# A change to a kernel

A Trainium2 kernel in raw Bass. Each change is traced through the code before it is run; then its result is given, and at the end why.

## The inputs

From the reference program:

~~~python
D_MODEL = 1024
BATCH = 1
SEQ = 128
DEPTH = 2
DEC_BATCH = 1
DEC_SEQ = 256
PAST_LEN = 128
GRID_W = 64
N_ATTN_LAYERS = (DEPTH + 1) // 2
N_FOURIER_LAYERS = DEPTH // 2
HEAD_DIM = 64
ATTN_WIDTH = D_MODEL // 2
N_HEADS = ATTN_WIDTH // HEAD_DIM
N_KV_HEADS = N_HEADS // 4
KV_GROUPS = N_HEADS // N_KV_HEADS
KV_WIDTH = N_KV_HEADS * HEAD_DIM
WINDOW = 128
Q_BLOCK = 128
POOL_WINDOWS = (2, 4, 8, 16)
POOL_GROUPS = len(POOL_WINDOWS)
POOL_WIDTH = D_MODEL // 2
POOL_GROUP_DIM = POOL_WIDTH // POOL_GROUPS
MIX_IN_A = ATTN_WIDTH + 2 * KV_WIDTH + POOL_WIDTH
MIX_OUT_A = ATTN_WIDTH + POOL_WIDTH
FOURIER_GROUPS = 4
FOURIER_WIDTH = D_MODEL
FOURIER_GROUP_DIM = FOURIER_WIDTH // FOURIER_GROUPS
N_EXPERT_GROUPS = 4
EXPERTS_PER_GROUP = 4
N_EXPERTS = N_EXPERT_GROUPS * EXPERTS_PER_GROUP
TOP_K = 2
D_EXPERT = D_MODEL // 2
ROPE_THETA = 10000.0
EPS = 1e-6
NEG = -1e30
kernel_name = "hybrid_dit_window_pool_fourier_hmoe_step"
~~~

## The kernel

This version passes the check below. Parts that the changes do not touch are left out, as marked.

~~~python
from contextlib import ExitStack
import concourse.bass as bass
# ... lines 3 to 8 stand in the diff
ACT = mybir.ActivationFunctionType
AX = mybir.AxisListType
P = 128
D = 1024
KT = D // P
L = 2
SEQ = 128
DEC = 256
TOK = SEQ + DEC
NT = TOK // P
PAST = 128
HD = 64
NH = 8
NKV = 2
AW = NH * HD
KVW = NKV * HD
PW = 512
NPG = 4
# ... lines 27 to 35 left out
FD = D // FG
HALF = 512
BLK = 64
PAIRS = 2 * TOK
NPAIR = NE // 2
NOV = (PAIRS - NE) // BLK
NTHR = -(-TOK // BLK) - 1
# ... lines 43 to 47 left out
SLOT = KT * HALF
ADA_C = 6 * D // HALF
# ... lines 50 to 55 left out
def constant_columns():
# ... lines 57 to 63 left out
    rows = {
        "iota": np.arange(2 * BLK),
        "eps": [EPS],
        "desc": np.arange(NG, 0, -1),
        "limit": BLK * np.arange(1, NTHR + 1),
        "tri": (np.arange(NE)[None, :] < np.arange(NE)[:, None]).astype(float).ravel(),
        "jrow": np.arange(NOV),
        "first": BLK * np.arange(NE),
        "shift": BLK * NE - BLK - BLK * np.arange(NE),
# ... lines 73 to 109 left out
def fourier_columns():
# ... lines 111 to 123 left out
    def dft(n, scale):
        a = 2 * np.pi * (np.outer(np.arange(n), np.arange(n)) % n) / n
        return np.cos(a) * scale, np.sin(a) * scale
# ... lines 127 to 139 left out
class Turns:
# ... lines 141 to 143 left out
        self.last = {}
        self.of = {}
    def fill(self, key, who, bank=None):
        if bank is None:
# ... lines 148 to 150 left out
        before = None
        if bank in self.last:
            _, _, who0, k0, _ = self.of[self.last[bank]]
            assert k0 is not None
            before = (who0, k0)
        self.of[key] = [bank, self.filled, who, None, before]
        self.last[bank] = key
# ... lines 158 to 160 left out
        self.of[key][3] = self.emptied[who]
# ... lines 162 to 166 left out
        self.last = {}
def plan():
# ... lines 169 to 188 left out
    def project(l):
        for hh in range(2):
            for i in range(NT):
                t.add(("out", l, hh, i), "dve")
                if (hh, i) == (1, 1):
# ... lines 194 to 294 left out
def build(nc, x_prompt, x_sample, cache_k, cache_v, ada_w,
# ... lines 296 to 301 left out
    ada_items = [cols(ada_w[l], HALF * n, HALF * (n + 1)) for l, n in ADA]
# ... lines 303 to 306 left out
    halves = lambda w: [cols(w, 0, HALF), cols(w, HALF, D)]
# ... lines 308 to 319 left out
        for end, at in ((4, 0), (18, N_WIN + 3), (20, N_WOUT + 2), (22, N_MIX1), (24, N_FOUT + 2)):
# ... lines 321 to 323 left out
    R_MIX, R_FFN, R_CCTX, R_C, R_PS = 0, L * KT, 2 * L * KT, 2 * L * KT + KT, 2 * L * KT + 2 * KT
# ... lines 325 to 327 left out
    with ctx:
        def sb(name, shape, dt=F32):
            return ctx.enter_context(nc.sbuf_tensor(name, shape, dt))
        def sem(name):
            return ctx.enter_context(nc.semaphore(name))
        ring = sb("ring", [P, NS, SLOT])
        x = sb("x", [P, NT, D])
        h = sb("h", [P, NT, D])
        T = sb("T", [P, KT, TOK])
        Z = sb("Z", [P, 7424])
        gate_b = sb("gate_b", [P, 2, D])
        special = sb("special", [P, max(N_ATT, N_FOUR)])
        cst = sb("cst", [P, N_CONST])
        before_bf, ones_bf = (sb(f"{k}_bf", [P, P], BF16)[:, :] for k in ("before", "ones"))
        Ms = sb("Ms", [P, NT + 1, NE], BF16)
        ada_row = sb("ada_row", [P, 2, HALF])
        rows = sb("rows", [N_ROWS, P])
        rows_silu = sb("rows_silu", [N_ROWS, P])
        brows = sb("brows", [N_BROWS, P])
        colv = sb("colv", [P, N_ROWS])
        bcol = sb("bcol", [P, N_BROWS])
        cond = sb("cond", [P, KT, 32])
        mcol = sb("mcol", [P, L, 6, KT, 2])
        router_w = sb("router_w", [P, L, KT, 32])
        router_b = sb("router_b", [P, L, NG + NE])
        sink_in = sb("sink_in", [P, NH])
        sink = sb("sink", [P, NH])
        qk_gain = sb("qk_gain", [P, 2, HD])
        pool_ws = sb("pool_ws", [P, NPG, P])
        ckT_in = sb("ckT_in", [P, KVW])
        cv = sb("cv", [P, KVW])
        stat = sb("stat", [P, 2, NT])
        z = Z[:, 0:NT * ZW].rearrange("p (t n) -> p t n", t=NT)
        at = NT * ZW
        qT = Z[:, at:at + 4 * TOK].rearrange("p (c n) -> p c n", c=4)
        at += 4 * TOK
        kT = Z[:, at:at + TOK + PAST]
        at += TOK + PAST
        PT = Z[:, at:at + 4 * TOK].rearrange("p (b n) -> p b n", b=4)
        at += 4 * TOK
        small = sb("small", [P, 160])
        ssq, rsq = small[:, 96:126], small[:, 128:158]
        PC = sb("PC", [P, NH, P])
# ... lines 371 to 373 left out
        PL = hflat[:, 0:NH * TOK].rearrange("p (h n) -> p h n", h=NH)
        N_BAND = ATT["band_ctx"][0]
        PB = special[:, N_BAND:N_BAND + 6 * TOK].rearrange("p (h n) -> p h n", h=6)
        assert N_BAND + 6 * TOK <= N_ATT
        def heads(i, a, b):
# ... lines 379 to 381 left out
            return PB[:, a:b, :] if b <= 6 else z[:, a - 6:b - 6, 0:TOK]
        def stats(i, half):
            at = 32 * i + 4 * half
            return [small[:, at + 8 * k:at + 8 * k + 4] for k in range(4)]
        sq = hflat[:, 0:NT * QKW].rearrange("p (t n) -> p t n", t=NT)
        rot0 = hflat[:, 0:QKW]
        rot1 = PT.rearrange("p b n -> p (b n)")[:, 0:QKW]
        qk = hflat[:, QKW:(1 + NT) * QKW].rearrange("p (t n) -> p t n", t=NT)
        uT = hflat.rearrange("p (c n) -> p c n", c=KT)
        VW = 2 * FH + 1
        v = Z[:, 0:NT * FG * VW].rearrange("p (t g n) -> p t g n", t=NT, g=FG)
        at = 0
        def zone(n):
            nonlocal at
            at += n
            return Z[:, at - n:at]
        at = 0
        B2 = 2 * BLK
        xT = zone(2 * KT * B2).rearrange("p (b k s) -> p b k s", b=2, k=KT)
# ... lines 401 to 414 stand in the diff
        rat = [0]
        def rtile(*shape):
            n = int(np.prod(shape))
            a = rt[:, rat[0]:rat[0] + n]
            rat[0] += n
            if len(shape) == 1:
                return a
            names = "abcd"[:len(shape)]
            return a.rearrange(f"p ({' '.join(names)}) -> p {' '.join(names)}",
                               **{k: s for k, s in zip(names[:-1], shape[:-1])})
        lg = rtile(NT, NG + NE)
        mg, sg, pg, ml, se, p1 = (rtile(NT) for _ in range(6))
        dg, eg, og, sc4, le, de, ee, o1, o2, le2 = (rtile(NT, 4) for _ in range(10))
        prod = rtile(NT, 4, 4)
        M12 = rtile(2, NT, NE)
        G = rtile(NT, NE)
        ge = rtile(NT, NE)
        MG = rtile(2, NT, NE)
        G12 = rtile(2, NT)
        c12 = rtile(2, NT)
        cmp5 = rtile(NE, NTHR)
        ovc, ovb, off, incl = (rtile(NE) for _ in range(4))
        eidf = rtile(NOV + 1)
        tri_p = rtile(NE, NE)
# ... lines 439 to 444 stand in the diff
        def att(name):
            a, w = ATT[name]
            return special[:, a:a + w]
        def four(name):
            a, w = FOUR[name]
            return special[:, a:a + w]
        ident = con("ident")
        banks = [ctx.enter_context(nc.psum_tensor(f"bank{i}", [P, HALF], F32)) for i in range(8)]
        psU, psT = banks[0:2]
        psC = psU
        psX, psD, psK = banks[2:4], banks[4:6], banks[6:8]
        arrived = [sem(f"arrived{i}") for i in range(NS)]
        small_in = sem("small_in")
        params_in = sem("params_in")
        x_in = [sem(f"x_in{t}") for t in range(NT)]
        special_in = sem("special_in")
        special_free = sem("special_free")
# ... lines 462 to 482 left out
        g_exp = sem("g_exp")
        ms_ready = sem("ms_ready")
        plan_ready = sem("plan_ready")
        middle_out_done = sem("middle_out_done")
        sums_ready = sem("sums_ready")
        late_half = sem("late_half")
        out_done = sem("out_done")
        kv_out_done = sem("kv_out_done")
        steps = ("sel_ready",
                 "weighted",
                 "gathered",
                 "x_cols",
                 "up_full",
                 "up_out",
                 "mid_full",
                 "silu_out",
                 "act_cols",
# ... lines 500 to 505 stand in the diff
        pairs = [{k: sem(f"{k}_{l}") for k in steps} for l in range(L)]
        overs = [{k: sem(f"over_{k}_{l}") for k in steps + ("weights", "done")} for l in range(L)]
        block = ctx.enter_context(nc.Block())
        def last_use(n):
            for l in range(L):
                q = n - n_exp[l]
                if 0 <= q < 3 * NE:
                    p, m = q // 6, q % 6
                    if m < 4:
                        return pairs[l]["up_full"], 2 * p + m // 2 + 1
                    return pairs[l]["down_full"], p + 1
            for m in range(len(ADA)):
                if ada_at(m) == n:
                    return full, turn[("ada", m)][1]
            for first, keys in ((N_WIN, [("z", c, NT - 1) for c in range(len(W_IN_COLS))]),
                                (N_WOUT, [("out", 0, c, NT - 1) for c in range(2)]),
                                (N_FIN, [("uT", 4 * c + 3) for c in range(2)]),
                                (N_FOUT, [("out", 1, c, NT - 1) for c in range(2)])):
                if first <= n < first + len(keys):
                    return full, turn[keys[n - first]][1]
# ... lines 526 to 539 left out
        def _(sp):
# ... lines 541 to 570 left out
            for l in range(L):
                n0, s, o = n_exp[l], pairs[l], overs[l]
# ... lines 573 to 634 left out
        def _(act):
# ... lines 636 to 638 left out
            def rms(s, t):
# ... lines 640 to 643 left out
                act.activation(h[:, t, :], x[:, t, :], ACT.Square, accum_out=stat[:, 0, t:t + 1])
                act.drain()
                act.activation(stat[:, 1, t:t + 1], stat[:, 0, t:t + 1], ACT.Sqrt, scale=1.0 / D, bias=con("eps"))\
                   .then_inc(rms_ready, 1)
            def ada_product(n):
# ... lines 649 to 651 left out
                emptied_inc(act.activation(ada_row[:, n % 2, :], b[:, :], ACT.Copy))
            def ada_read(n):
                l, cc = ADA[n]
                if cc in GATE_CHUNKS:
# ... lines 656 to 658 left out
                    for k in range(2):
                        b = stage_bank(("gate", n, k), act)
                        emptied_inc(act.activation(gate_b[:, k, HALF * (cc % 2):HALF * (cc % 2 + 1)], b[:, :], ACT.Copy))
# ... lines 662 to 667 left out
            def affine(s, t):
# ... lines 669 to 672 left out
                for k in range(4):
                    last = act.activation(T[:, k, t * P:(t + 1) * P], b[:, k * P:(k + 1) * P], ACT.Identity,
                                          scale=mcol[:, l, 3 * f + 1, k, c:c + 1], bias=mcol[:, l, 3 * f, k, c:c + 1])
# ... lines 676 to 685 left out
            def exps(i, half):
                act.wait_ge(p_max, 2 * i + half + 1)
                w = SEQ if i == 0 else TOK
                mx, nmx, den, es = stats(i, half)
                for n in range(4):
                    pr = heads(i, 4 * half + n, 4 * half + n + 1)[:, 0, 0:w]
                    act.activation(pr, pr, ACT.Exp, bias=nmx[:, n:n + 1], accum_out=den[:, n:n + 1])
                act.activation(es, es, ACT.Exp).then_inc(p_exp, 1)
            def turned(i, half):
                w = SEQ if i == 0 else TOK
                for n in range(4 * half, 4 * half + 4):
# ... lines 697 to 699 left out
                    emptied_inc(act.activation(PT[:, n % 4, 0:w], b[:, 0:w], ACT.Copy))
            def z_copy(cc, i):
                if turn[("z", cc, i)][2] == "act":
                    b = stage_bank(("z", cc, i), act)
                    w, a = W_IN_COLS[cc], sum(W_IN_COLS[:cc])
                    emptied_inc(act.activation(z[:, i, a:a + w], b[:, 0:w], ACT.Copy))
# ... lines 706 to 726 left out
            act.activation(rsq, ssq, ACT.Sqrt, scale=1.0 / HD, bias=con("eps")).then_inc(qk_rms_ready, 1)
            for i in range(NT):
                z_copy(2, i)
            for g in range(NPG + 1):
                if g < NPG:
# ... lines 732 to 734 left out
                    emptied_inc(act.activation(pooled[:, g % 2, :], b[:, 0:TOK], ACT.Copy))
                if g > 0:
                    b = stage_bank(("pooled", g - 1), act)
                    emptied_inc(act.activation(T[:, 4 + g - 1, :], b[:, 0:TOK], ACT.Identity,
                                               scale=colv[:, R_PS + g - 1:R_PS + g]))
            ada(4, 7)
            for cc in range(NH // 2):
                b = stage_bank(("qT", cc), act)
                emptied_inc(act.activation(qT[:, cc, :], b[:, 0:TOK], ACT.Copy))
            b = stage_bank("kT", act)
            emptied_inc(act.activation(kT, b[:, 0:TOK + PAST], ACT.Copy))
# ... lines 746 to 758 left out
            ada(14, 16)
            turned(1, 1)
            exps(2, 1)
            ada_product(16)
            turned(2, 0)
            ada_product(17)
            turned(2, 1)
            def tokens(l, i):
                for hh in range(2):
                    b = stage_bank(("tokens", l, i, hh), act)
                    emptied_inc(act.activation(h[:, i, HALF * hh:HALF * (hh + 1)], b[:, :], ACT.Copy))
            def moe(l):
                def up_copy(s, e, u):
                    act.wait_ge(s["up_full"], e + 1)
                    act.activation(up_s[:, u, :], psU[:, :], ACT.Copy).then_inc(s["up_out"], 1)
                def silu(s, e):
                    act.wait_ge(s["mid_full"], e + 1)
                    mid = psT[:, :].rearrange("p (k s) -> p k s", k=FC)
# ... lines 777 to 795 stand in the diff
                       .then_inc(pairs[l]["x_cols"], 1)
                with act.Fori(0, NPAIR // 2) as i:
                    for b in range(2):
                        pair(i * 2 + b, b)
                act.wait_ge(plan_ready, l + 1)
                blocks = act.value_load(plan_i[0:1, NOV:NOV + 1], min_val=0, max_val=NOV)
                with act.If(blocks > 0):
                    with act.Fori(0, NOV) as j:
                        with act.If(j < blocks):
# ... lines 805 to 811 stand in the diff
                    ada_product(20)
                    rms(2, 1)
                    affine(2, 0)
                    rms(2, 2)
                    ada_product(21)
                    affine(2, 1)
                    affine(2, 2)
                    ada_read(20)
                    ada_read(21)
                    for g in range(FG):
                        b = stage_bank(("uT", 2 * g + 1), act)
                        emptied_inc(act.activation(uT[:, 2 * g + 1, :], b[:, 0:TOK], ACT.Copy))
                    for g in range(FG):
                        for i in range(NT):
                            if turn[("v", i, g)][2] == "act":
                                b = stage_bank(("v", i, g), act)
                                emptied_inc(act.activation(v[:, i, g, :], b[:, 0:VW], ACT.Copy))
                    middle = banks[turn["fM"][0]]
                    def middle_out(g):
                        act.wait_ge(dve_emptied, turn[("fT", 2 * g)][3])
                        return act.activation(T[0:1, 2 * g + 1, :], middle[32 * g:32 * g + 1, 0:TOK], ACT.Copy)\
                                  .then_inc(middle_out_done, 1)
                    for g in range(FG):
                        b = stage_bank(("fT", 2 * g + 1), act)
                        emptied_inc(act.activation(T[:, 2 * g + 1, :], b[:, 0:TOK], ACT.Copy))
# ... lines 837 to 844 left out
                emptied_inc(act.activation(lrow, b[:, 0:TOK], ACT.Copy))
# ... lines 846 to 859 left out
        def _(dve):
# ... lines 861 to 866 left out
            def norm(s, t):
# ... lines 868 to 870 left out
                dve.tensor_scalar(h[:, t, :], x[:, t, :], stat[:, 0, t:t + 1], None, ALU.mult).then_inc(normed, 1)
            def affine(s, t):
# ... lines 873 to 875 left out
                for k in range(4):
                    last = dve.tensor_scalar(T[:, 4 + k, t * P:(t + 1) * P], b[:, k * P:(k + 1) * P],
                                             mcol[:, l, 3 * f + 1, 4 + k, c:c + 1], mcol[:, l, 3 * f, 4 + k, c:c + 1],
                                             ALU.mult, ALU.add)
                emptied_inc(last)
            def ada_read(n):
# ... lines 882 to 888 left out
                if cc in (3, 9):
# ... lines 890 to 898 left out
                    dve.scalar_tensor_tensor(sc, sc, 1.0, gain, ALU.add, ALU.mult).then_inc(affine_ready, 1)
# ... lines 900 to 903 left out
            def gated_add(l):
                dve.wait_ge(act_emptied, turn[("gate", MIX_GATE[l] + 1, 1)][3])
                for hh in range(2):
                    for i in range(NT):
                        b = stage_bank(("out", l, hh, i), dve)
                        cs = slice(HALF * hh, HALF * (hh + 1))
                        n = NT * hh + i
                        gated = scratch[:, HALF * (n % 2):HALF * (n % 2 + 1)]
                        emptied_inc(dve.tensor_tensor(gated, b[:, :], gate_b[:, min(i, 1), cs], ALU.mult))
                        settle()
                        last = dve.tensor_tensor(x[:, i, cs], x[:, i, cs], gated, ALU.add)
                        if hh == 1:
# ... lines 916 to 937 left out
            def weighted(s, b, w):
                dve.tensor_scalar(g6, g6, -float(w), None, ALU.add)
                dve.tensor_tensor(S6[:, :, 0:w], S6[:, :, 0:w], bc(c6.unsqueeze(2), 2 * NT, w), ALU.mult)
# ... lines 941 to 944 left out
            def slots_of_tokens():
                dve.tensor_tensor(MG, M12, bc(G.unsqueeze(1), 2, NT, NE), ALU.mult)
# ... lines 947 to 949 left out
            def route(l):
                b = stage_bank(("router", l), dve)
                parts = b[:, 0:TOK].rearrange("p (t q n) -> p t n q", t=NT, q=4)[:, :, 0:NG + NE, :]
# ... lines 953 to 958 left out
                dve.tensor_tensor(dg, lg[:, :, 0:NG], bc(mg.unsqueeze(2), NT, NG), ALU.subtract).then_inc(g_shifted, 1)
                settle()
                dve.scalar_tensor_tensor(sc4, dg, 0.0, bc(descending, NT, NG), ALU.is_equal, ALU.mult)
                settle()
                first_largest(og)
                dve.tensor_tensor(prod, lg[:, :, NG:].rearrange("p t (g e) -> p t e g", g=NG),
                                  bc(og.unsqueeze(2), NT, EPG, NG), ALU.mult)
# ... lines 966 to 970 left out
                dve.tensor_tensor(de, le, bc(ml.unsqueeze(2), NT, EPG), ALU.subtract).then_inc(g_shifted, 1)
                settle()
                dve.scalar_tensor_tensor(sc4, de, 0.0, bc(descending, NT, EPG), ALU.is_equal, ALU.mult)
                settle()
                first_largest(o1)
                dve.scalar_tensor_tensor(le2, o1, LOWEST, le, ALU.mult, ALU.add)
# ... lines 977 to 981 left out
                dve.tensor_tensor(sc4, sc4, bc(descending, NT, EPG), ALU.mult)
                settle()
                first_largest(o2)
                for n, o in enumerate((o1, o2)):
                    dve.tensor_tensor(M12[:, n].rearrange("p t (g e) -> p t g e", g=NG),
                                      bc(og.unsqueeze(3), NT, NG, EPG), bc(o.unsqueeze(2), NT, NG, EPG), ALU.mult)
# ... lines 988 to 992 left out
                dve.tensor_scalar(ge, rank, float(BLK), float(BLK * NE), ALU.is_ge, ALU.mult)
                dve.tensor_tensor(G, rank, bc(con("first").unsqueeze(1), NT, NE), ALU.add)
# ... lines 995 to 1000 left out
                one_hot(pairs[l], 2 * BLK)
# ... lines 1002 to 1008 left out
                dve.tensor_tensor(tri_p, bc(ovc.unsqueeze(1), NE, NE),
                                  con("tri").rearrange("p (e f) -> p e f", e=NE), ALU.mult)
                settle()
                dve.tensor_tensor(ee, ee, bc(se.unsqueeze(2), NT, EPG), ALU.mult)
# ... lines 1013 to 1015 left out
                dve.tensor_tensor(prod[:, :, 0, :], ee, o1, ALU.mult)
                dve.tensor_tensor(prod[:, :, 1, :], ee, o2, ALU.mult)
                dve.tensor_tensor(incl, ovb, ovc, ALU.add)
                dve.scalar_tensor_tensor(off, ovb, float(BLK), con("shift"), ALU.mult, ALU.add)
# ... lines 1020 to 1023 left out
                dve.tensor_scalar(off, off, -float(BLK * NE), 1.0 / (BLK * NE), ALU.add, ALU.mult)
                settle()
                dve.tensor_tensor(p1, c12[:, 0, :], c12[:, 1, :], ALU.add)
                dve.tensor_tensor(ge, ge, bc(off.unsqueeze(1), NT, NE), ALU.mult)
                add_reduce(eidf[:, 0:NOV], cmp_j)
                settle()
                dve.reciprocal(p1, p1)
                dve.tensor_tensor(G, G, ge, ALU.add)
                dve.tensor_scalar(eidf[:, 0:NOV], eidf[:, 0:NOV], float(NE - 1), None, ALU.min)
                settle()
                dve.tensor_tensor(p1, p1, pg, ALU.mult)
                dve.tensor_copy(plan_i[:, :], eidf).then_inc(plan_ready, 1)
                slots_of_tokens()
                dve.tensor_tensor(c12, c12, bc(p1.unsqueeze(1), 2, NT), ALU.mult)
                settle()
                weighted(pairs[l], 0, 2 * BLK)
            def moe(l):
                def gather_out(s, n, b, q, w):
                    dve.wait_ge(s["gathered"], n + 1)
                    dve.tensor_copy(xT[:, b, 4 * q:4 * q + 4, 0:w], psX[q][:, 0:4 * w].rearrange("p (k s) -> p k s", k=4))\
                       .then_inc(s["x_cols"], 1)
                def hidden(s, e, u):
# ... lines 1046 to 1051 stand in the diff
                        a = acc[:, n // 2, HALF * (n % 2):HALF * (n % 2 + 1)]
                        dve.tensor_tensor(a, a, psK[n % 2][:, :], ALU.add).then_inc(s["back_out"], 1)
                def select(s, b, w, before=None):
                    one_hot(s, w)
                    settle()
                    if before is not None:
                        dve.wait_ge(s["comb_full"], before)
# ... lines 1059 to 1064 stand in the diff
                    gather_out(s, p * 2 + 3, 1 - b, 1, w)
                    hidden(s, p * 2 + 1, 1)
                    if not first:
                        add_back(s, p - 1)
                s, o = pairs[l], overs[l]
                dve.wait_ge(zeroed, l + 2)
                dve.wait_ge(s["gathered"], 2)
                pair(s, 0, 0, first=True)
                pair(s, 1, 1)
                with dve.Fori(1, NPAIR // 2 - 1) as i:
                    for b in range(2):
# ... lines 1076 to 1096 stand in the diff
                for i in range(NT):
                    dve.tensor_tensor(acc[:, i, :], acc[:, i, :], gate_b[:, min(i, 1), :], ALU.mult)
                settle()
                for i in range(NT):
                    dve.tensor_tensor(x[:, i, :], x[:, i, :], acc[:, i, :], ALU.add)
                settle()
# ... lines 1103 to 1109 stand in the diff
                    ins = dve.tensor_tensor(x[:, i, cs], x[:, i, cs], gated, ALU.add)
                    if n % 2:
                        ins.then_inc(x_ready, 1)
                        if l == 0 and i > 0:
                            norm(2, i - 1)
            dve.wait_ge(small_in, loads[small_in])
            dve.tensor_copy(before_bf, con("before"))
            dve.tensor_copy(ones_bf, con("ones"))
            dve.memset(Ms[:, NT, :], 0.0)
            b = stage_bank("rows", dve)
            dve.wait_ge(zeroed, 1)
            dve.tensor_copy(colv[:, :], b[:, 0:N_ROWS])
            dve.tensor_copy(bcol[:, :], b[:, P:P + N_BROWS])
            for k, r in enumerate((R_CCTX, R_C)):
                last = dve.tensor_copy(cond[:, :, k], b[:, 2 * P + r:2 * P + r + KT])
            emptied_inc(last)
            norm(0, 0)
            ada(0, 2)
# ... lines 1128 to 1150 left out
            dve.tensor_tensor(zq, zq, bc(rq, NT, NQK, HD), ALU.mult)
            settle()
            for i in range(NT):
                dve.tensor_tensor(qk[:, i, 0:AW].rearrange("p (c k d) -> p k c d", k=NKV, d=HD),
                                  z[:, i, 0:AW].rearrange("p (k c d) -> p k c d", k=NKV, d=HD),
                                  bc(qk_gain[:, 0, :].unsqueeze(1).unsqueeze(1), NKV, NH // NKV, HD), ALU.mult)
            kz = zq[:, :, NH:NQK]
            dve.tensor_tensor(qk[:, :, AW:QKW].rearrange("p t (h d) -> p t h d", d=HD), kz,
                              bc(qk_gain[:, 1, :].unsqueeze(1).unsqueeze(1), NT, NKV, HD), ALU.mult)\
# ... lines 1160 to 1162 left out
            for i in (1, 2):
# ... lines 1164 to 1166 left out
                dve.tensor_tensor(r0, zi, bc(cosr, NQK, HD), ALU.mult)
# ... lines 1168 to 1170 left out
                for b2 in range(2):
                    sn = s5[:, :, b2, :].unsqueeze(1)
                    dve.tensor_tensor(r5[:, :, :, b2, :], z5[:, :, :, 1 - b2, :], bc(sn, NQK, 2, HD // 4), ALU.mult)
# ... lines 1174 to 1178 left out
            def scores(i, half):
                w = SEQ if i == 0 else TOK
                a, e = 4 * half, 4 * half + 4
                for n in range(a, e):
                    b = stage_bank(("score", i, n), dve)
                    out = heads(i, n, n + 1)[:, 0, :]
                    if i == 0:
                        emptied_inc(dve.tensor_scalar(out, b[:, 0:w], HD ** -0.5, None, ALU.mult))
                    else:
                        m = att("mask")[:, (i - 1) * TOK:i * TOK]
                        emptied_inc(dve.scalar_tensor_tensor(out, b[:, 0:w], HD ** -0.5, m, ALU.mult, ALU.add))
# ... lines 1190 to 1199 left out
                dve.tensor_scalar(nmx, mx, -1.0, None, ALU.mult)
                dve.tensor_tensor(es, sink[:, a:e], mx, ALU.subtract).then_inc(p_max, 1)
            def normalize(i, half):
                w = SEQ if i == 0 else TOK
# ... lines 1204 to 1209 left out
                for n in range(4):
                    pr = heads(i, 4 * half + n, 4 * half + n + 1)[:, 0, 0:w]
                    last = dve.tensor_scalar(pr, pr, den[:, n:n + 1], None, ALU.mult)
# ... lines 1213 to 1248 left out
            def halves_apart(key, g, out, op0, op1):
                b = stage_bank((key, 2 * g), dve)
                dve.wait_ge(act_emptied, turn[(key, 2 * g + 1)][3])
                dve.tensor_tensor(out[:, 2 * g, :], b[:, 0:TOK], out[:, 2 * g + 1, :], op0)
                settle()
                emptied_inc(dve.tensor_tensor(out[:, 2 * g + 1, :], b[:, 0:TOK], out[:, 2 * g + 1, :], op1))
            for g in range(FG):
                halves_apart("uT", g, uT, ALU.add, ALU.subtract)
# ... lines 1257 to 1261 left out
            for g in range(FG):
                halves_apart("fT", g, T, ALU.subtract, ALU.add)
# ... lines 1264 to 1267 left out
        def _(pe):
            def begin(key):
                bank, n, who, k, before = turn[key]
                if before is not None:
# ... lines 1272 to 1276 left out
            def item(n, w=HALF):
# ... lines 1278 to 1324 left out
            def project(l, n0):
                for hh in range(2):
                    w = item(n0 + hh)
                    for i in range(NT):
                        b = begin(("out", l, hh, i))
                        if l == 0 and hh == 0:
                            done_by(("oT", i), ("pooled", NPG - 1))
                        if l == 1 and (hh, i) == (0, 0):
                            done_by(("fT", KT - 4))
                            pe.wait_ge(middle_out_done, FG - 1)
                        for k in range(KT):
                            if l == 1 and (hh, i, k) == (0, 0, KT - 2):
# ... lines 1337 to 1339 left out
                        if (hh, i) == (1, 1):
# ... lines 1341 to 1344 left out
            def tokens(l, t):
                for hh in range(2):
                    b = begin(("tokens", l, t, hh))
                    for q in range(4):
                        last = pe.transpose(b[:, q * P:(q + 1) * P], T[:, 4 * hh + q, t * P:(t + 1) * P], ident)
                    last.then_inc(full, 1)
            def route(l):
                pe.wait_ge(params_in, loads[params_in])
                logits = begin(("logits", l))
                for t in range(NT):
# ... lines 1355 to 1357 left out
                    for k in range(KT):
                        q = k % 4
                        cs = slice(t * P, (t + 1) * P)
                        last = pe.matmul(logits[32 * q:32 * q + 32, cs], router_w[:, l, k, :], T[:, k, cs],
# ... lines 1362 to 1366 left out
                for t in range(NT):
                    last = pe.transpose(b[:, t * P:(t + 1) * P], lrow[:, t * P:(t + 1) * P], ident)
# ... lines 1369 to 1384 left out
            def moe(l):
                s, o = pairs[l], overs[l]
# ... lines 1387 to 1396 left out
                def up(s, b, s0, w1, w3):
                    for k in range(KT):
                        for q, w in enumerate((w1, w3)):
                            last = pe.matmul(psU[BLK * q:BLK * (q + 1), :], xT[:, b, k, s0:s0 + BLK], w[:, k, :],
                                             start=(k == 0), stop=(k == KT - 1), skip_group_check=True)
                    last.then_inc(s["up_full"], 1)
                def middle(s, u):
                    for k in range(FC):
                        last = pe.transpose(psT[:, k * P:(k + 1) * P], up_s[:, u, k * P:(k + 1) * P], ident)
                    last.then_inc(s["mid_full"], 1)
                def combine_rows(s, b, w):
                    for t in range(NT):
                        last = pe.transpose(psC[0:w, t * P:(t + 1) * P], CT[:, b, t, 0:w], ident)
                    last.then_inc(s["comb_full"], 1)
                def down(k, hh, ws):
                    for u, w2 in enumerate(ws):
                        last = pe.matmul(psD[hh][BLK * u:BLK * (u + 1), :], aT[:, u, k, :], w2[:, k, HALF * hh:HALF * (hh + 1)],
                                         start=(k == 0), stop=(k == FC - 1), skip_group_check=True)
# ... lines 1415 to 1423 stand in the diff
                    def weights(*ks):
                        for k in ks:
                            n = n0 + k
                            pe.wait_ge(arrived[n % NS], i * 16 + 16 * (n // NS + 1))
                    def backs(ns):
                        for m in ns:
                            if m == 0:
                                pe.wait_ge(s["down_out"], p)
                                pe.wait_ge(s["comb_out"], p)
                            if isinstance(p, int) and p == 1:
                                if m >= 2:
                                    pe.wait_ge(s["back_out"], m - 1)
                            else:
                                pe.wait_ge(s["back_out"], p * (2 * NT) + (m - 1 - 2 * NT))
                            back(s, m, 1 - b, 2 * BLK)
                    for u in range(2):
                        if u == 0:
                            pe.wait_ge(s["x_cols"], p * 2 + 2)
                            if not first:
                                pe.wait_ge(s["comb_out"], p)
# ... lines 1444 to 1446 left out
                        up(s, b, BLK * u, slot(2 * u, KT), slot(2 * u + 1, KT))
                        if last:
                            backs(range(NT * u, NT * (u + 1)))
                        else:
# ... lines 1451 to 1453 left out
                            gather(u, 2 * BLK, s)
                        pe.wait_ge(s["up_out"], p * 2 + (u + 1))
                        if u == 1 or not first:
# ... lines 1457 to 1459 left out
                    combine_rows(s, b, 2 * BLK)
                    for n in range(2 * FC):
                        if not first and not last and n < 2 * NT:
                            backs([n])
                        if n == 0:
                            pe.wait_ge(s["act_cols"], p * 2 + 2)
                            if not first:
                                pe.wait_ge(s["down_out"], p)
                            weights(4, 5)
                        if last and n == FC:
                            pe.wait_ge(late_half, 16 * (l + 1))
                        done = down(n // 2, n % 2, (slot(4, FC), slot(5, FC)))
                    done.then_inc(s["down_full"], 1)
                pe.wait_ge(s["sel_ready"], 1)
                gather(0, 2 * BLK, s)
                gather(1, 2 * BLK, s)
                pair(0, 0, 0, first=True)
                pair(1, 1, 1)
                with pe.Fori(1, NPAIR // 2 - 1) as i:
                    for b in range(2):
                        pair(i * 2 + b, i * 2 + b, b)
                pair(NPAIR - 2, NPAIR - 2, 0)
                pair(NPAIR - 1, NPAIR - 1, 1, last=True)
                pe.wait_ge(plan_ready, l + 1)
                blocks = pe.value_load(plan_i[0:1, NOV:NOV + 1], min_val=0, max_val=NOV)
                with pe.If(blocks > 0):
# ... lines 1486 to 1491 stand in the diff
                            gather(0, BLK, o)
                            gather(1, BLK, o)
                            pe.wait_ge(o["x_cols"], j * 2 + 2)
                            pe.wait_ge(o["weights"], j * 48 + 48)
                            ow = [ring[:, m, :].rearrange("p (k n) -> p k n", k=KT if m < 2 else FC) for m in range(3)]
                            up(o, 0, 0, ow[0], ow[1])
                            pe.wait_ge(o["weighted"], j + 1)
                            pe.wait_ge(o["up_out"], j + 1)
                            middle(o, 0)
                            combine_rows(o, 0, BLK)
                            pe.wait_ge(o["act_cols"], j + 1)
                            for n in range(2 * FC):
                                done = down(n // 2, n % 2, ow[2:])
                            done.then_inc(o["down_full"], 1)
# ... lines 1506 to 1513 stand in the diff
                pe.wait_ge(s["down_out"], NPAIR)
                for n in range(2 * NT):
                    if n >= 2:
                        pe.wait_ge(s["back_out"], (NPAIR - 1) * 2 * NT + n - 1)
                    back(s, n, 1, 2 * BLK)
            pe.wait_ge(small_in, loads[small_in])
            pe.wait_ge(cond_rows, 1)
            b = begin("rows")
            pe.transpose(b[:, 0:N_ROWS], rows[:, :], ident[0:N_ROWS, 0:N_ROWS])
            pe.transpose(b[:, P:P + N_BROWS], brows[:, :], ident[0:N_BROWS, 0:N_BROWS])
            pe.transpose(b[:, 2 * P:2 * P + N_ROWS], rows_silu[:, :], ident[0:N_ROWS, 0:N_ROWS]).then_inc(full, 1)
            done_by("rows")
            for n in range(3):
                ada_product(n)
                if n > 0:
                    ada_read(n - 1)
            norm(0, 0, 1)
# ... lines 1531 to 1548 left out
            def pooled_map(g):
                done_by(("pool", g))
                b = begin(("pooled", g))
                pe.matmul(b[:, 0:TOK], pool_ws[:, g, :], pooled[:, g % 2, :], start=True, stop=True).then_inc(full, 1)
            for g in range(NPG):
                b = begin(("pool", g))
                cs = slice(U0 + g * P, U0 + (g + 1) * P)
                pe.matmul(b[:, 0:SEQ], z[:, 0, cs], att("band_ctx")[:, g * P:(g + 1) * P], start=True, stop=True)
                bl = att("band_lat").rearrange("p (g s t) -> p g s t", g=NPG, s=2)
                for q in range(2):
                    last = pe.matmul(b[:, SEQ:TOK], z[:, 1 + q, cs], bl[:, g, q, :], start=(q == 0), stop=(q == 1))
# ... lines 1560 to 1573 left out
            pe.transpose(b[:, TOK:TOK + PAST], ckT_in[:, :], ident).then_inc(full, 1)
            done_by("kT")
            def scores(i, half):
                for n in range(4 * half, 4 * half + 4):
                    cc, kv = n // 2, n % 2
                    b = begin(("score", i, n))
                    rows_ = slice(HD * kv, HD * (kv + 1))
                    q = qT[rows_, cc, i * P:(i + 1) * P]
                    keys = kT[rows_, 0:SEQ] if i == 0 else kT[rows_, SEQ:TOK + PAST]
# ... lines 1583 to 1641 left out
            for cc in range(2):
                w = item(N_FIN + cc)
                for q in range(4):
# ... lines 1645 to 1656 left out
                    for k in range(KT):
                        last = pe.matmul(b[:, 0:TOK], w[:, k, q * P:(q + 1) * P], T[:, k, :], start=(k == 0), stop=(k == KT - 1))
# ... lines 1659 to 1670 left out
            def along_tokens(out, g, a, e, part):
                pe.matmul(out[:, 0:SEQ], v[:, 0, g, a:e], four("time_ctx")[:, part * SEQ:(part + 1) * SEQ],
                          start=True, stop=True, skip_group_check=True)
                for q in range(2):
                    last = pe.matmul(out[:, SEQ:TOK], v[:, 1 + q, g, a:e], tl[:, q, part, :],
                                     start=(q == 0), stop=(q == 1), skip_group_check=True)
                return last
            b = begin("fM")
            for g in range(FG):
                last = along_tokens(b[32 * g:32 * g + 1, :], g, 0, 1, 0)
            last.then_inc(full, 1)
            for g in range(FG):
                along_tokens(begin(("fT", 2 * g)), g, 1, 1 + FH, 0).then_inc(full, 1)
                along_tokens(begin(("fT", 2 * g + 1)), g, 1 + FH, VW, 1).then_inc(full, 1)
            project(1, N_FOUT)
            route(1)
            moe(1)
NAMES = ["x_prompt", "x_sample", "cache_k", "cache_v", "c", "c_ctx", "ada_w", "ada_b", "norm_mix",
         "norm_ffn", "a_w_in", "a_q_norm", "a_k_norm", "a_sink", "pool_w", "pool_scale", "a_w_out",
         "f_w_in", "f_w_out", "router_g_w", "router_g_b", "router_e_w", "router_e_b", "moe_w1",
         "moe_w3", "moe_w2"]
# ... lines 1692 to 1698 stand in the diff
    heads = arrays["a_w_out"][:, 0:AW].reshape(1, NKV, NH // NKV, HD, D).transpose(0, 2, 1, 3, 4)
    arrays["a_w_out"] = np.concatenate([heads.reshape(1, AW, D), arrays["a_w_out"][:, AW:]], 1)
    arrays["f_w_in"] = np.ascontiguousarray(arrays["f_w_in"][:, :, slot_order(FEATURE_SLOTS)])
    arrays["f_w_out"] = np.ascontiguousarray(arrays["f_w_out"][:, slot_order(FREQ_SLOTS), :])
    arrays["rows"] = np.concatenate([arrays.pop(name).reshape(-1, P) for name in
                                     ("norm_mix", "norm_ffn", "c_ctx", "c", "pool_scale", "ada_b")])
    for name, columns in (("const", constant_columns()), ("att_const", attention_columns()),
                          ("four_const", fourier_columns())):
        arrays[name] = np.concatenate([np.asarray(v, np.float32) for v in columns.values()], 1)
    for name, a in arrays.items():
        args.append(nc.dram_tensor(f"in_{name}", a.shape, F32, kind="ExternalInput").ap())
    outs = {"y_prompt": (1, SEQ, D), "y_sample": (1, DEC, D),
            "new_cache_k": (1, 1, SEQ, NKV, HD), "new_cache_v": (1, 1, SEQ, NKV, HD)}
    for name, shape in outs.items():
        args.append(nc.dram_tensor(name, shape, F32, kind="ExternalOutput").ap())
    build(nc, *args)
    got = run_bass_kernel_spmd(nc, [{f"in_{k}": a for k, a in arrays.items()}], core_ids=[0]).results[0]
    return tuple(got[name] for name in outs)
~~~

## The check

Each version is built for the chip and then run in the instruction-level simulator with its race detector on. The run must end, and the outputs must be finite and agree with the reference within bounds. A version can fail by a data race, a semaphore race, a deadlock, NaN or inf, wrong values, a read of memory that it has not written, or a refusal by the build. The simulator fills memory that was never written with NaN and refuses most reads of bytes that still belong to an earlier tile.

## Change 1, to the kernel above

~~~diff
--- before.py
+++ after.py
@@ -3,6 +3,7 @@
 from concourse import mybir
 import numpy as np
 F32 = mybir.dt.float32
+F32R = mybir.dt.float32r
 BF16 = mybir.dt.bfloat16
 I32 = mybir.dt.int32
 ALU = mybir.AluOpType
@@ -401,14 +402,13 @@
         up_s = zone(2 * DE).rearrange("p (b n) -> p b n", b=2)
         sil = zone(FC * BLK).rearrange("p (k s) -> p k s", k=FC)
         aT = zone(2 * FC * BLK).rearrange("p (u k s) -> p u k s", u=2, k=FC)
-        ys = zone(D)
-        ys_over = xT[:, 1].rearrange("p k s -> p (k s)")
         Sel = zone(NT * B2).rearrange("p (t s) -> p t s", t=NT)
         CT = zone(2 * NT * B2).rearrange("p (b t s) -> p b t s", b=2, t=NT)
-        Cs = zone(2 * TOK).rearrange("p (b n) -> p b n", b=2)
+        lrow = zone(TOK)
+        weighted_rows = zone(TOK)
         S12 = special[:, N_FOUR:N_FOUR + 2 * NT * B2].rearrange("p (a t s) -> p a t s", a=2, t=NT)
         assert at <= 7424 and N_FOUR + 2 * NT * B2 <= N_ATT
-        lrow = Cs[:, 0, :]
+        gated_rows = xT[:, 1].rearrange("p k s -> p (k s)")
         acc = T[:, :, :].rearrange("p k n -> p (k n)").rearrange("p (t n) -> p t n", t=NT)
         scratch = special[:, 0:D]
         rt = PC[:, :, :].rearrange("p h n -> p (h n)")
@@ -439,6 +439,9 @@
         cmp_j = tri_p[:, 0:NOV, :]
         assert rat[0] <= NH * P
         plan_i = sb("plan_i", [P, NOV + 1], I32)
+        ys = sb("ys", [P, 2, D], F32R)
+        Cs = sb("Cs", [P, 2, TOK], F32R)
+        row_weight = sb("row_weight", [P, 2])
         def con(name, n=None):
             a, w = CONST[name]
             return cst[:, a:a + w]
@@ -500,6 +503,7 @@
                  "comb_full",
                  "comb_out",
                  "down_full",
+                 "down_high",
                  "down_out",
                  "back_full",
                  "back_out")
@@ -777,19 +781,21 @@
                     act.activation(sil, mid[:, :, 0:BLK], ACT.Silu).then_inc(s["silu_out"], 1)
                 def comb_copy(s, p, b, w):
                     act.wait_ge(s["comb_full"], p + 1)
-                    act.activation(Cs[0:w, b, :], psC[0:w, 0:TOK], ACT.Copy).then_inc(s["comb_out"], 1)
-                def down_copy(s, p, w):
+                    act.activation(weighted_rows[0:w, :], psC[0:w, 0:TOK], ACT.Copy, accum_out=row_weight[0:w, b:b + 1])
+                    act.activation(Cs[0:w, b, :], psC[0:w, 0:TOK], ACT.Sign).then_inc(s["comb_out"], 1)
+                def down_high(s, p, b, w):
                     act.wait_ge(s["down_full"], p + 1)
-                    out = ys if s is pairs[l] else ys_over
+                    act.wait_ge(s["comb_out"], p + 1)
                     for hh in range(2):
-                        last = act.activation(out[0:w, HALF * hh:HALF * (hh + 1)], psD[hh][0:w, :], ACT.Copy)
-                    last.then_inc(s["down_out"], 1)
+                        last = act.activation(ys[0:w, 0, HALF * hh:HALF * (hh + 1)], psD[hh][0:w, :], ACT.Copy,
+                                              scale=row_weight[0:w, b:b + 1])
+                    last.then_inc(s["down_high"], 1)
                 def pair(p, b):
                     for u in range(2):
                         up_copy(pairs[l], p * 2 + u, u)
                         silu(pairs[l], p * 2 + u)
                     comb_copy(pairs[l], p, b, 2 * BLK)
-                    down_copy(pairs[l], p, 2 * BLK)
+                    down_high(pairs[l], p, b, 2 * BLK)
                 for q in range(2):
                     act.wait_ge(pairs[l]["gathered"], q + 1)
                     act.activation(xT[:, 0, 4 * q:4 * q + 4, :], psX[q][:, :].rearrange("p (k s) -> p k s", k=4), ACT.Copy)\
@@ -805,7 +811,7 @@
                             up_copy(overs[l], j, 0)
                             silu(overs[l], j)
                             comb_copy(overs[l], j, 0, BLK)
-                            down_copy(overs[l], j, BLK)
+                            down_high(overs[l], j, 0, BLK)
             for l in range(L):
                 if l == 1:
                     rms(2, 0)
@@ -1046,6 +1052,13 @@
                     dve.wait_ge(s["silu_out"], e + 1)
                     mid = psT[:, :].rearrange("p (k s) -> p k s", k=FC)
                     dve.tensor_tensor(aT[:, u], sil, mid[:, :, BLK:2 * BLK], ALU.mult).then_inc(s["act_cols"], 1)
+                def down_low(s, p, b, w):
+                    dve.wait_ge(s["down_high"], p + 1)
+                    for hh in range(2):
+                        cs = slice(HALF * hh, HALF * (hh + 1))
+                        last = dve.scalar_tensor_tensor(ys[0:w, 1, cs], psD[hh][0:w, :], row_weight[0:w, b:b + 1],
+                                                        ys[0:w, 0, cs], ALU.mult, ALU.subtract)
+                    last.then_inc(s["down_out"], 1)
                 def add_back(s, p, n0=0, n1=2 * NT):
                     for n in range(n0, n1):
                         dve.wait_ge(s["back_full"], p * (2 * NT) + (n + 1))
@@ -1059,6 +1072,8 @@
                     weighted(s, b, w)
                 def pair(s, p, b, first=False):
                     w = 2 * BLK
+                    if not first:
+                        down_low(s, p - 1, 1 - b, w)
                     select(s, 1 - b, w, None if first else p)
                     gather_out(s, p * 2 + 2, 1 - b, 0, w)
                     hidden(s, p * 2, 0)
@@ -1076,21 +1091,26 @@
                         pair(s, i * 2 + b, b)
                 pair(s, NPAIR - 2, 0)
                 last = NPAIR - 1
+                down_low(s, last - 1, 0, 2 * BLK)
                 add_back(s, last - 1, 0, NT)
                 hidden(s, last * 2, 0)
                 add_back(s, last - 1, NT, 2 * NT)
                 hidden(s, last * 2 + 1, 1)
+                down_low(s, last, 1, 2 * BLK)
                 dve.wait_ge(plan_ready, l + 1)
                 dve.sem_inc(o["done"], 1)
                 blocks = dve.value_load(plan_i[0:1, NOV:NOV + 1], min_val=0, max_val=NOV)
                 with dve.If(blocks > 0):
+                    add_back(o, 0)
+                    dve.memset(Cs[:, 1, :], 0.0)
                     with dve.Fori(0, NOV) as j:
                         with dve.If(j < blocks):
                             select(o, 0, BLK)
                             for q in range(2):
                                 gather_out(o, j * 2 + q, 0, q, BLK)
                             hidden(o, j, 0)
-                            add_back(o, j)
+                            down_low(o, j, 0, BLK)
+                            add_back(o, j + 1)
                             dve.drain().then_inc(o["done"], 1)
                 dve.drain().then_inc(sums_ready, 1)
                 dve.wait_ge(act_emptied, turn[("gate", LAST_GATE[l] + 1, 1)][3])
@@ -1103,7 +1123,7 @@
                 for n in range(2 * NT):
                     i, cs = n // 2, slice(HALF * (n % 2), HALF * (n % 2 + 1))
                     dve.wait_ge(s["back_full"], last * 2 * NT + n + 1)
-                    gated = ys_over[:, HALF * (n % 2):HALF * (n % 2 + 1)]
+                    gated = gated_rows[:, HALF * (n % 2):HALF * (n % 2 + 1)]
                     dve.tensor_tensor(gated, psK[n % 2][:, :], gate_b[:, min(i, 1), cs], ALU.mult)\
                        .then_inc(s["back_out"], 1)
                     settle()
@@ -1415,9 +1435,10 @@
                     return last
                 def back(s, n, b, w):
                     t, hh = n // 2, n % 2
-                    rows_in = ys if s is pairs[l] else ys_over
-                    pe.matmul(psK[n % 2][:, :], Cs[0:w, b, t * P:(t + 1) * P], rows_in[0:w, HALF * hh:HALF * (hh + 1)],
-                              start=True, stop=True).then_inc(s["back_full"], 1)
+                    for part in range(2):
+                        last = pe.matmul(psK[n % 2][:, :], Cs[0:w, b, t * P:(t + 1) * P],
+                                         ys[0:w, part, HALF * hh:HALF * (hh + 1)], start=(part == 0), stop=(part == 1))
+                    last.then_inc(s["back_full"], 1)
                 def slot(k, kk):
                     return ring[:, (n0 + k) % NS, :].rearrange("p (k n) -> p k n", k=kk)
                 def pair(i, p, b, first=False, last=False):
@@ -1486,6 +1507,10 @@
                     pe.wait_ge(s["comb_out"], NPAIR)
                     pe.wait_ge(s["down_out"], NPAIR)
                     pe.wait_ge(s["back_out"], (NPAIR - 1) * 2 * NT)
+                    for n in range(2 * NT):
+                        if n >= 2:
+                            pe.wait_ge(o["back_out"], n - 1)
+                        back(o, n, 1, 2 * BLK)
                     with pe.Fori(0, NOV) as j:
                         with pe.If(j < blocks):
                             pe.wait_ge(o["sel_ready"], j + 1)
@@ -1506,8 +1531,7 @@
                             pe.wait_ge(o["comb_out"], j + 1)
                             pe.wait_ge(o["down_out"], j + 1)
                             for n in range(2 * NT):
-                                if n >= 2:
-                                    pe.wait_ge(o["back_out"], j * (2 * NT) + (n - 1))
+                                pe.wait_ge(o["back_out"], j * (2 * NT) + (2 * NT + n - 1))
                                 back(o, n, 0, BLK)
                 pe.wait_ge(sums_ready, l + 1)
                 pe.wait_ge(s["comb_out"], NPAIR)
@@ -1692,7 +1716,7 @@
 def kernel(**inputs):
     import concourse.bacc as bacc
     from concourse.bass_utils import run_bass_kernel_spmd
-    nc = bacc.Bacc("TRN2", target_bir_lowering=False, num_devices=1)
+    nc = bacc.Bacc("TRN2", target_bir_lowering=False, num_devices=1, dynamic_dma_scratch_size=1024)
     arrays, args = {}, []
     for name in NAMES:
         arrays[name] = np.ascontiguousarray(inputs[name])
~~~

### Trace

1. The hunks, in order.
   - Adds `F32R`.
   - Zones in `Z`: `ys`, `ys_over` and `Cs` go; `lrow` and `weighted_rows` come (TOK each). `gated_rows` is the old `xT[:, 1]` view.
   - New tensors: `ys` [P,2,1024] F32R, `Cs` [P,2,384] F32R, `row_weight` [P,2].
   - New semaphore `down_high`.
   - ACT: `comb_copy` writes weights and their sum, then a Sign into `Cs`. `down_high` scales psD into `ys[:,0]`.
   - DVE: `down_low` writes `ys[:,1]` and now increments `down_out`; calls at each non-first pair start, before the last drain, after the last pair, and per overflow block. Also `add_back(o, 0)`, a memset of `Cs[:,1]`, and `add_back(o, j + 1)`.
   - DVE tail: `gated_rows`.
   - PE: `back` is two accumulating matmuls; six extra backs precede the overflow loop; the overflow back wait is shifted by 6.
   - DMA scratch becomes 1024.

2. Zones: xT 0–2048, up_s to 3072, sil to 3328, aT to 3840, Sel to 4224, CT to 4992, lrow to 5376, weighted_rows to 5760, under 7424. Does moving Sel, CT and lrow down hit live data? ZW is left out; with the printed total 7424, NT*ZW = 7424-1536-512-1536 = 3840. The three now lie where qT was. qT is read by the score matmuls, which PE issues before `project(0)` and `route(0)`; the logits that ACT copies to `lrow` come later in PE order. In layer 1, `v` comes from the bottom of `Z`, and project(1) separates its readers from the routing writes. No collision appears in the printed lines.

3. Space: added 8192 + 3072 + 8 = 11272 bytes per partition. The scratch setting gives some back; the total is unprintable since NS and the special widths are left out. The scratch matters only to SWDGE rings, and the Pool code is not printed.

4. Mathematics. psC row s holds one slot's combine weights over tokens; a slot serves one token, so the sum is that token's weight or 0. `accum_out` gives that sum, Sign gives 1 or 0. High is the rounded w·psD; `scalar_tensor_tensor(psD * w - high)` gives the remainder. PE sums Sign·high + Sign·low, which is weight × row. Empty slots give 0·0. Two experts in one pair sit in different slots, so a token chosen twice has two ones. A top-two softmax weight is positive, hence Sign is 1. Values hold.

5. Is `row_weight` read before it lands? ACT writes it in the first of two activations; `down_high` waits `comb_out >= p + 1`, raised by the second. The Trainium skill calls ScalarE a strict FIFO, so this later completion covers the first. DVE's reader waits `down_high`, later again. Overwrite at p+2 of the same b: DVE runs `down_low(p)` at the start of pair p+1 and only then `select` for p+2, whose `weighted` precedes `comb_full` p+3. Ordered.

6. `ys` is single-buffered. ACT writes high for p after `down_full` = p+1. PE issues backs of p-1 (six of them, n = 0..5 of 8 downs) before the down that carries the increment; for the last pair they come in the u loop. So readers are finished. psD: PE's next down waits `down_out >= p`, now raised by DVE after ACT's read and its own. DVE reads psD only after `down_high`, so the two engines do not meet in that bank.

7. Trips. p=0: no `down_low`; DVE selects 1, gathers out, does hidden 0 and 1. PE downs 0, `down_full`=1; ACT `down_high`=1. p=1: DVE `down_low(0, b=0)` gives `down_out`=1; PE back 0 waits 1. p=4 (b=0): `down_low(3, 1)`, `down_out`=4, backs wait 4. p=7: `down_low(6, 0)` stands before `add_back(6, 0, NT)`, while PE's `backs` at u=0 needs `down_out >= 7`, satisfied. Then `down_low(7, 1)` gives 8 = NPAIR. Can DVE block PE at a pair start? `down_low(p-1)` needs only PE's pair p-1 downs, which need hidden p-1 and `add_back(p-2)`, both already passed on DVE. No cycle.

8. Overflow, blocks > 0. PE waits `comb_out` 8, `down_out` 8, `back_out` 42, then issues six backs on `o` from `Cs[:,1]`. Their `back_full` is 1..6; `add_back(o, 0)` waits 1..6 and gives `back_out` 6. For j=0 DVE waits 7..12. PE at j=0, n=0 waits 0+6-1=5: psK[0] was last emptied by addition n=4, count 5. n=1 waits 6. At j=1, n=0 waits 11, right. At j=NOV-1 the same formula holds.

9. Does the memset race? It follows a wait for `back_full` 6, so `Cs[:,1]` is read out. The final backs read it after `sums_ready`, raised by a DVE drain. Their product is 0 times finite `ys`: rows 0–63 from the block, 64–127 still the last pair's. The last pair is thus counted once, in `acc`, which DVE gates afterwards. With blocks = 0 the old tail runs on intact `Cs[:,1]` and `ys`.

10. Overflow `Cs[:,0]`, `ys` and psD for block j: PE issued backs of j-1 before the downs of j, and waited `o["down_out"]` j. `row_weight[:,0]` was last read by `down_low(6)`, or by block j-1 before its successor's select. The `acc` add of last-1 and `add_back(o, 0)` are joined through PE's `back_out` 42 wait.

11. Operands: both matmul operands are F32R, K=128 or 64, N=512 in one bank, start then stop. Producers write the F32R tiles by ACT, DVE and memset. `down_low` takes one PSUM tensor. Sign is not listed by name among the cheap fillers in the Trainium skill's sets, but it has budget 1 and the back end loads tables. The skill does not say whether memset takes float32r.

12. Weighing: no ordering gap or count error remains. The riskiest new access is the reuse of `ys` by overflow blocks while the last pair's rows are pending, closed by the early six backs in PE order before any overflow down. Residual doubt sits in the F32R memset, the space and the small DMA scratch. The forecast is a pass.

Verdict before the run: it passes the check (chance of passing: 78 in 100).

### Result

The version was refused by the build.

~~~text
AssertionError: memset: ap has dtype dt.float32r, which MEMSET cannot write (the compiler back end fails NEFF generation with NCC_IXCG864, an ISA check); memset a float32 bitcast of the access pattern instead, ap.bitcast(dt.float32), which fills it with the constant's float32 bits (a float32r matmul truncates the low 12 mantissa bits of whatever the tile holds)
  line 1738, in kernel: build(nc, *args)
  line 865, in build: @block.vector
  line 1264, in _: moe(0)
  line 1105, in moe: dve.memset(Cs[:, 1, :], 0.0)
~~~

## Trying a fix

The message refuses `dve.memset(Cs[:, 1, :], 0.0)` in `moe(0)` because that access pattern has dtype float32r, which MEMSET cannot write. The change allocates `Cs` as `F32R` and adds this memset before the overflow loop; step 11 left open whether the dtype was legal, and step 12 kept it as a doubt. The zeros are needed: the six early backs on `o` already add the last pair, and the final backs read `Cs[:, 1, :]` again after `sums_ready`. A repair must keep the store at the same place and give it a legal dtype. A float32 view of the same bytes does so and leaves both matmul operands `F32R`; retyping the tile would lose that. The other printed memset fills `Ms`, which is BF16, so it does not share the fault.

~~~diff
--- before.py
+++ after.py
@@ -1103,5 +1103,5 @@
                 with dve.If(blocks > 0):
                     add_back(o, 0)
-                    dve.memset(Cs[:, 1, :], 0.0)
+                    dve.memset(Cs[:, 1, :].bitcast(F32), 0.0)
                     with dve.Fori(0, NOV) as j:
                         with dve.If(j < blocks):
~~~

The view covers the same 384 words per partition, and zero has the same bits in both dtypes, so truncation of the low mantissa bits changes nothing. No semaphore count, order or space total moves. The build reached this line only after the tiles were allocated and `down_low` was accepted. The remaining risk is a fault hidden behind the refusal: the `F32R` matmuls in `back`, the small DMA scratch, or the numerical bounds. The recounted waits support a pass. Chance of passing: 80 in 100.

The patched version passed the check.

The run confirms the refusal was the memset's dtype and that the patched version keeps within the check's bounds; it was not run on a chip. The patch cures the fault for the check: the store now has a legal type and writes the same zeros. It gives up no part of the change and adds no order. The store did not have to stay at the same place, as the try says: the overflow blocks use `Cs[:, 0, :]`, so a point on DVE inside the `blocks > 0` branch, after the overflow loop and before the drain that raises `sums_ready`, would serve too. Whether `blocks` exceeded 0 in the run, so that the store executed, is not shown.

## Why change 1 failed

The rule that decides the case is the builder's: MEMSET cannot write an access pattern of dtype float32r, and this is checked as the instruction is built. The run-time value of `blocks` therefore plays no part, and no semaphore or schedule is involved. Before change 1, `Cs` was a zone of `Z`, which `sb` allocates as `F32` by default, and no printed line cleared it with a memset, so the question did not arise.

On a chip. The build refuses this version, so no program exists and nothing reaches a chip.

The trace in hindsight. Step 11 is where the trace went wrong. It wrote "Producers write the F32R tiles by ACT, DVE and memset" and then left the memset's legality open, and step 12 carried that as residual doubt under a forecast of a pass. The deciding instruction was named, but never decided.

Two printed lines held the conflict: `Cs = sb("Cs", [P, 2, TOK], F32R)` and `dve.memset(Cs[:, 1, :], 0.0)`. Only the builder's rule for MEMSET was missing. Step 9 examined the same memset for its order and its effect on the sums, not for its dtype. Its count holds: the memset follows the wait for `back_full` 6.

Two other recounts hold: 11272 bytes of new tensors in step 3, and in step 8 the wait of 5 at j=0, n=0 and 11 at j=1, n=0. The doubts in step 12 about space and the small scratch did not come true, since the patched version keeps both and passed.

To carry over. When a change gives a tile the dtype float32r, check every instruction that writes the tile against what that instruction may write, one by one. A memset cannot write the float32r access pattern, even where the matmuls and copies on the same tile are accepted; a float32 bitcast of the access pattern, as the message states, cures it.
